# A change to a kernel

A Trainium2 kernel in raw Bass. Each change is traced through the code before it is run; then its result is given, and at the end why.

## The inputs

From the reference program:

~~~python
D_MODEL = 1024
BATCH = 1
SEQ = 2048
DEPTH = 1
MIX_WIDTH = D_MODEL
HGRN_WIDTH = D_MODEL // 2
HGRN_EXPAND = 128
HGRN_HEADS = HGRN_WIDTH // HGRN_EXPAND
HGRN_DV = HGRN_WIDTH // HGRN_HEADS
HGRN_CHUNK = 64
FOX_WIDTH = MIX_WIDTH - HGRN_WIDTH
FOX_HEAD_DIM = 64
FOX_HEADS = FOX_WIDTH // FOX_HEAD_DIM
Q_BLOCK = 128
D_FF = 4 * D_MODEL
NORM_EPS = 1e-6
SPLIT_SIZES = (HGRN_WIDTH, HGRN_WIDTH, HGRN_WIDTH, HGRN_WIDTH,
               FOX_WIDTH, FOX_WIDTH, FOX_WIDTH, FOX_HEADS)
IN_COLS = sum(SPLIT_SIZES)
SPLIT_POINTS = tuple(int(v) for v in np.cumsum(SPLIT_SIZES)[:-1])
kernel_name = "hymba_hgrn2_fox_hybrid"
_drawn_inputs = setup_inputs
def setup_inputs(seed: int = 0) -> dict:
    key = jax.random.key(seed)
    ks = jax.random.split(key, 12)
    f32 = jnp.float32
    x = jax.random.normal(ks[0], (BATCH, SEQ, D_MODEL), f32)
    lower_bounds = 0.1 * jax.random.normal(ks[1], (DEPTH, HGRN_WIDTH), f32)
    norm1_w = 1.0 + 0.02 * jax.random.normal(ks[2], (DEPTH, D_MODEL), f32)
    w_in = jax.random.normal(ks[3], (DEPTH, D_MODEL, IN_COLS), f32) * D_MODEL ** -0.5
    fox_f_bias = jax.random.uniform(ks[4], (DEPTH, FOX_HEADS), f32, minval=0.0, maxval=3.0)
    q_norm_w = 1.0 + 0.02 * jax.random.normal(ks[5], (DEPTH, FOX_HEAD_DIM), f32)
    k_norm_w = 1.0 + 0.02 * jax.random.normal(ks[6], (DEPTH, FOX_HEAD_DIM), f32)
    hgrn_norm_w = 1.0 + 0.02 * jax.random.normal(ks[7], (DEPTH, HGRN_DV), f32)
    w_out = jax.random.normal(ks[8], (DEPTH, MIX_WIDTH, D_MODEL), f32) * MIX_WIDTH ** -0.5
    norm2_w = 1.0 + 0.02 * jax.random.normal(ks[9], (DEPTH, D_MODEL), f32)
    w_up = jax.random.normal(ks[10], (DEPTH, D_MODEL, D_FF), f32) * D_MODEL ** -0.5
    w_down = jax.random.normal(ks[11], (DEPTH, D_FF, D_MODEL), f32) * D_FF ** -0.5
    return {"x": x, "lower_bounds": lower_bounds, "norm1_w": norm1_w, "w_in": w_in,
            "fox_f_bias": fox_f_bias, "q_norm_w": q_norm_w, "k_norm_w": k_norm_w,
            "hgrn_norm_w": hgrn_norm_w, "w_out": w_out, "norm2_w": norm2_w,
            "w_up": w_up, "w_down": w_down}
def setup_inputs(seed=0):
    import zlib
    import numpy as np
    out = dict(_drawn_inputs(seed))
    spreads = {}
    factors = {'q_norm_w': 8.0, 'k_norm_w': 8.0, 'hgrn_norm_w': 6.681, 'norm2_w': 3.372}
    for name, (base, spread) in spreads.items():
        noise = np.random.default_rng([zlib.crc32(name.encode()), seed]).standard_normal(out[name].shape)
        drawn = base * np.exp(spread * noise) if base else spread * noise
        out[name] = __import__('jax').numpy.asarray(drawn.astype(out[name].dtype))
    for name, factor in factors.items():
        out[name] = (out[name] * factor).astype(out[name].dtype)
    return out
~~~

## The kernel

This version passes the check below. Parts that the changes do not touch are left out, as marked.

~~~python
from contextlib import ExitStack
import concourse.bass as bass
from concourse import mybir
F32 = mybir.dt.float32
F32R = mybir.dt.float32r
ALU = mybir.AluOpType
ACT = mybir.ActivationFunctionType
AX = mybir.AxisListType
P = 128
BANK = 512
S = 2048
DM = 1024
DT = DM // P
TT = S // P
HH = 4
FH = 8
FD = 64
DFF = 4 * DM
EPS = 1e-6
NT = 5
V_, FQ_, FK_, FV_, G_ = range(NT)
# ... lines 22 to 31 left out
def place_under(nc, names, shapes):
    with ExitStack() as early:
        return [early.enter_context(nc.sbuf_tensor(name, shape, F32)) for name, shape in zip(names, shapes)]
def three_pass(nc, out, l_hi, l_lo, r_hi, r_lo, first, last):
    nc.tensor.matmul(out, l_hi, r_hi, start=first, stop=False)
    nc.tensor.matmul(out, l_hi, r_lo, start=False, stop=False)
    return nc.tensor.matmul(out, l_lo, r_hi, start=False, stop=last)
def constants(nc, ctx, inp):
    def sb(name, shape, dt=F32):
        return ctx.enter_context(nc.sbuf_tensor(name, shape, dt))
    c = {
        "ident": sb("ident", [P, P]),
        "neg_half": sb("neg_half", [P, FH]),
        "eps_dm": sb("eps_dm", [P, 1]),
        "eps_fd": sb("eps_fd", [P, FH]),
# ... lines 47 to 53 stand in the diff
    small_in = ctx.enter_context(nc.semaphore("small_in"))
    pool_step = ctx.enter_context(nc.semaphore("const_pool_step"))
    act_step = ctx.enter_context(nc.semaphore("const_act_step"))
    lb_step = ctx.enter_context(nc.semaphore("const_lb_step"))
    lb_work = sb("lb_work", [P, 3, HH])
    with nc.Block() as block:
        @block.sync
        def _(sp):
            with nc.allow_non_contiguous_dma(reason="512 values"):
                sp.dma_start(c["lb"][:], inp["lower_bounds"].rearrange("l (h p) -> p (l h)", p=P)).then_inc(small_in, 16)
            sp.dma_start(c["hgrn_w"][:], bcast(inp["hgrn_norm_w"], P)).then_inc(small_in, 16)
            sp.dma_start(c["qk_w"][:, 0, :], bcast(inp["q_norm_w"], FD)).then_inc(small_in, 16)
            sp.dma_start(c["qk_w"][:, 1, :], bcast(inp["k_norm_w"], FD)).then_inc(small_in, 16)
            sp.wait_ge(small_in, 64)
        @block.gpsimd
        def _(pool):
            nc.gpsimd.memset(c["neg_half"][:], -0.5)
            nc.gpsimd.memset(c["eps_dm"][:], DM * EPS)
            nc.gpsimd.memset(c["eps_fd"][:], FD * EPS)
            nc.gpsimd.memset(c["eps_p"][:], P * EPS)
            nc.gpsimd.memset(c["ident"][:], 0.0).then_inc(pool_step, 1)
            pool.wait_ge(pool_step, 1)
            nc.gpsimd.affine_select(out=c["ident"][:], in_=c["ident"][:], compare_op=ALU.not_equal, fill=1.0,
                                    base=0, pattern=[[-1, P]], channel_multiplier=1).then_inc(pool_step, 1)
            pool.wait_ge(pool_step, 2)
        @block.vector
        def _(dve):
            dve.wait_ge(small_in, 64)
            nc.vector.tensor_tensor(lb_work[:, 0, :], c["lb"][:], c["lb"][:], ALU.subtract).then_inc(lb_step, 1)
            nc.vector.tensor_scalar(c["qk_w"][:, 0, :], c["qk_w"][:, 0, :], -1.0, None, ALU.mult)
            nc.vector.tensor_scalar(c["qk_w"][:, 1, :], c["qk_w"][:, 1, :], float(FD) ** 0.5, None, ALU.mult)
            nc.vector.tensor_scalar(c["hgrn_w"][:], c["hgrn_w"][:], float(P) ** 0.5, None, ALU.mult)
            dve.wait_ge(act_step, 1)
            nc.vector.reciprocal(lb_work[:, 2, :], lb_work[:, 1, :]).then_inc(lb_step, 1)
            dve.wait_ge(lb_step, 2)
            nc.vector.tensor_tensor(lb_work[:, 0, :], lb_work[:, 1, :], lb_work[:, 2, :], ALU.mult).then_inc(lb_step, 1)
            dve.wait_ge(lb_step, 3)
            nc.vector.tensor_tensor(c["lb"][:], lb_work[:, 0, :], lb_work[:, 0, :], ALU.subtract).then_inc(lb_step, 1)
            dve.wait_ge(lb_step, 4)
            nc.vector.tensor_scalar(c["one_minus_lb"][:], c["lb"][:], -1.0, 1.0, ALU.mult, ALU.add).then_inc(lb_step, 1)
            dve.wait_ge(lb_step, 5)
        @block.scalar
        def _(act):
            act.wait_ge(lb_step, 1)
            nc.scalar.activation(lb_work[:, 1, :], lb_work[:, 0, :], ACT.Exp).then_inc(act_step, 1)
            act.wait_ge(act_step, 1)
# ... lines 100 to 106 stand in the diff
    COLS = [1024, 2048, 2560, 3072, 1536, 0, 512]
    FF = 3584
    raw_ring, x_ring = Ring(NRAW), Ring(2)
    def sem(name):
        return ctx.enter_context(nc.semaphore("p_" + name))
    x_in = [sem(f"x_in{k}") for k in range(2)]
    raw_in = [sem(f"raw_in{k}") for k in range(NRAW)]
    stored = [sem(f"stored{k}") for k in range(4)]
# ... lines 115 to 120 stand in the diff
    with ExitStack() as own:
        def sb(name, shape, dt=F32):
            return own.enter_context(nc.sbuf_tensor("p_" + name, shape, dt))
        ht_hi, ht_lo = sb("ht_hi", [P, DT, S], F32R), sb("ht_lo", [P, DT, S], F32R)
        w_hi = sb("w_hi", [P, NW, BANK], F32R)
        _, first_raw = place_under(nc, ["p_w_lo_low", "p_first_raw"], [[P, DT, BANK]] * 2)
        w_lo = sb("w_lo", [P, NW, BANK], F32R)
        raw = sb("raw", [P, NRAW, BANK])
        stage = sb("stage", [P, 4, BANK])
        xt = sb("xt", [P, 2, DM])
# ... lines 131 to 141 stand in the diff
        def raw_piece(m):
            return first_raw[:, m, :] if m < DT else raw[:, m % NRAW, :]
        def each_group(eng, body):
            with eng.Fori(0, 2) as i:
# ... lines 146 to 153 left out
        def _(sp):
            def load_x(t, slot):
                sp.dma_start(xt[:, slot, :], x_tiles[t]).then_inc(x_in[slot], 16)
# ... lines 157 to 162 left out
            sp.dma_start(w1[:], bcast(inp["norm1_w"], DM)).then_inc(w1_in, 16)
            for k in range(DT // 2):
                sp.dma_start(first_raw[:, 2 * k:2 * k + 2, :],
                             w_in[:, 2 * k:2 * k + 2, COLS[0]:COLS[0] + BANK]).then_inc(first_in[k], 16)
# ... lines 167 to 172 stand in the diff
                def body(i, j, last):
                    if ch == 0 and not (last and j >= 1):
# ... lines 175 to 180 left out
                    if ch < NT:
                        dst = tok_out[ch, 4 * i + j]
                    else:
                        dst = ch_out[ch - NT, i, :, j * BANK:(j + 1) * BANK]
                    sp.dma_start(dst, stage[:, j, :]).then_inc(stored[j], 16)
                if ch + 1 < CH:
# ... lines 187 to 194 stand in the diff
            def tile_rstd(t, slot):
                pool.wait_ge(squared, 2 * t + 2)
                nc.gpsimd.tensor_tensor(rstd[:, slot:slot + 1], ss[:, slot, 0:1], ss[:, slot, 1:2],
                                        ALU.add).then_inc(rstd_step, 1)
                pool.wait_ge(rstd_step, 3 * t + 1)
                nc.gpsimd.tensor_tensor(rstd[:, slot:slot + 1], rstd[:, slot:slot + 1], c["eps_dm"][:],
                                        ALU.add).then_inc(rstd_step, 1)
# ... lines 202 to 230 left out
        def _(act):
# ... lines 232 to 237 left out
            def tile_hi(t, slot):
                act.wait_ge(tp_ready, t + 1)
                nc.scalar.copy(ht_hi[:, :, bass.ds(t * P, P)], tpv[:, slot]).then_inc(ht_hi_done, 1)
            def cut_hi(m):
# ... lines 242 to 245 left out
                if m >= NW:
                    ch, d = divmod(m - NW, DT)
                    if d == DT - 1:
                        act.wait_ge(acc_ready, 16 * (ch + 1))
# ... lines 250 to 255 stand in the diff
            square_tile(0, 1)
            for m in (2, 3):
# ... lines 258 to 262 left out
            nc.scalar.copy(ff_hi[:], ff_raw[:]).then_inc(ffw_hi_done, 1)
            for ch in range(CH):
                def body(i, j, last):
                    n = 16 * ch + 4 * i + j
                    if ch == 0:
                        if not (last and j == 3):
                            tile_hi(4 * i + j + 1, (j + 1) % 2)
                        if not (last and j >= 2):
# ... lines 271 to 276 stand in the diff
                        act.wait_ge(banks_free, 4 + n)
                        nc.scalar.activation(work[:], acc[:, j, :],
# ... lines 279 to 281 left out
        def _(dve):
            def scale_tile(t, slot):
                dve.wait_ge(rstd_step, 3 * t + 3)
                nc.vector.scalar_tensor_tensor(xt[:, slot, :], xt[:, slot, :], rstd[:, slot:slot + 1], w1[:],
                                               ALU.mult, ALU.mult).then_inc(scaled, 1)
            def tile_lo(t, slot):
                dve.wait_ge(ht_hi_done, t + 1)
                nc.vector.tensor_tensor(ht_lo[:, :, bass.ds(t * P, P)], tpv[:, slot],
                                        ht_hi[:, :, bass.ds(t * P, P)].bitcast(F32), ALU.subtract).then_inc(ht_lo_done, 1)
# ... lines 291 to 296 stand in the diff
            dve.wait_ge(w1_scaled, 1)
# ... lines 298 to 304 left out
            for ch in range(CH):
                def body(i, j, last):
                    n = 16 * ch + 4 * i + j
                    if ch == 0:
                        if not (last and j == 3):
# ... lines 310 to 315 stand in the diff
                        k = n - 16 * FQ_
                        dve.wait_ge(act_out, k + 1)
                        nc.vector.tensor_reduce(qss[:, j % 2, :], work[:].rearrange("p (h e) -> p h e", h=FH),
# ... lines 319 to 326 stand in the diff
                        nc.vector.tensor_tensor(heads, src.rearrange("p (h e) -> p h e", h=FH),
                                                c["qk_w"][:, ch - FQ_:ch - FQ_ + 1, :].broadcast_to([P, FH, FD]),
                                                ALU.mult).then_inc(dve_step, 1)
                        dve.wait_ge(dve_step, k + 1)
                        dve.wait_ge(qk_rstd, 2 * k + 2)
                        nc.vector.tensor_tensor(heads, heads, qrs[:, j % 2, :].unsqueeze(2).broadcast_to([P, FH, FD]),
                                                ALU.mult).then_inc(banks_free, 1)
                    elif ch == G_:
                        k = n - 32
                        dve.wait_ge(act_out, 32 + n - 16 * G_ + 1)
                        nc.vector.tensor_tensor(dst, src, work[:], ALU.mult).then_inc(dve_step, 1)
                        dve.wait_ge(dve_step, 32 + n - 16 * G_ + 1)
# ... lines 339 to 350 left out
        def _(pe):
            def transpose_tile(t, slot):
                pe.wait_ge(scaled, t + 1)
                for d in range(DT):
                    last = nc.tensor.transpose(tpv[:, slot, d, :], xt[:, slot, d * P:(d + 1) * P], c["ident"][:])
                last.then_inc(tp_ready, 1)
            transpose_tile(0, 0)
            def token_major(ch, first):
                for t in range(TT):
                    tok = slice(t * P, (t + 1) * P)
                    if first:
                        if t + 1 < TT:
                            pe.wait_ge(ht_lo_done, t)
# ... lines 364 to 374 stand in the diff
                            pe.wait_ge(w_lo_done, DT * ch + d + 1)
                        m = three_pass(nc, acc[:, t % 4, :], ht_hi[:, d, tok], ht_lo[:, d, tok], w_hi[:, s, :],
                                       w_lo[:, s, :], d == 0, d == DT - 1)
# ... lines 378 to 383 stand in the diff
                    with pe.Fori(0, 4) as g:
                        pe.wait_ge(banks_free, 16 * ch + 4 * k + g + 1)
                        for d in range(DT):
# ... lines 387 to 389 left out
                            tok = bass.ds(g * BANK, BANK)
                            m = three_pass(nc, acc[:, g, :], w_hi[:, s, col], w_lo[:, s, col], ht_hi[:, d, tok],
# ... lines 392 to 401 stand in the diff
UN = BANK // P
def recurrence(nc, ctx, c, tok_in, ch_in, mix_out):
    def sem(name):
        return ctx.enter_context(nc.semaphore("r_" + name))
    q_in, f_in, v_in, g_in = ([sem(f"{n}_in{k}") for k in range(4)] for n in "qfvg")
    stored = [sem(f"stored{k}") for k in range(2)]
    (zeroed, blank_done, mask_step, masks_done, k_done, lnf_done, b_done, eb_done, d_done, e_done, ql_done, kl_done, a_ready, pm_done,
     kdt_ready, kdt_done, kdv_ready, s_done, o_ready, osq_done, orstd, fin) = (sem(n) for n in (
         "zeroed", "blank_done", "mask_step", "masks_done", "k_done", "lnf_done", "b_done", "eb_done", "d_done", "e_done", "ql_done",
         "kl_done", "a_ready", "pm_done", "kdt_ready", "kdt_done", "kdv_ready", "s_done", "o_ready",
         "osq_done", "orstd", "fin"))
    with ExitStack() as own:
        def sb(name, shape, dt=F32):
            return own.enter_context(nc.sbuf_tensor("r_" + name, shape, dt))
        def ps(name, shape):
            return own.enter_context(nc.psum_tensor("r_" + name, shape, F32))
# ... lines 418 to 431 left out
        mix = sb("mix", [P, 2, UN, P])
# ... lines 433 to 435 left out
        block = own.enter_context(nc.Block())
# ... lines 437 to 465 left out
        def _(sp):
            def load(h, u):
                sp.dma_start(q[:, u, :], ch_in[0, h, :, u * BANK:(u + 1) * BANK]).then_inc(q_in[u], 16)
                sp.dma_start(f[:, u, :], ch_in[1, h, :, u * BANK:(u + 1) * BANK]).then_inc(f_in[u], 16)
                for dst, group, done in ((v, V_, v_in), (g, G_, g_in)):
                    src = tok_in[group, u * UN:(u + 1) * UN, :, bass.ds(h * P, P)].rearrange("t p e -> p t e")
                    sp.dma_start(dst[:, u], src).then_inc(done[u], 16)
            def prologue():
                for u in range(3):
                    load(0, u)
            def unit(h, u):
                sp.wait_ge(fin, 16 * h + 4 * u + 4)
                dst = mix_out[u * UN:(u + 1) * UN, :, bass.ds(h * P, P)].rearrange("t p e -> p t e")
                sp.dma_start(dst, mix[:, u % 2]).then_inc(stored[u % 2], 16)
                if not (isinstance(h, int) and u > 0):
                    load(*nxt(h, u, 3))
            each_head(sp, prologue, unit, lambda h: None)
            for n in range(2):
                sp.wait_ge(stored[n], 16 * 2 * HH)
# ... lines 485 to 505 left out
                nc.gpsimd.tensor_copy(mask[:, LV, :], c["ident"][:]).then_inc(mask_step, 1)
# ... lines 507 to 727 left out
QG = KB // 4
SW = 2 * BANK
FAR = 2.0 ** 100
# ... lines 731 to 733 left out
    def next(self):
        return Head(self.n + 1, 1 - self.slot, self.half + self.slot)
# ... lines 736 to 742 left out
S_RING, T_RING, LAG = 3, 4, 3
S_ITEMS = sum(len(tile_parts(i)) for i in range(KB))
T_ITEMS = sum(4 * g + 4 for g in range(QG))
PREP = 3 * QG
RING = T_ITEMS + PREP + QG
assert RING % T_RING == 0 and S_ITEMS % S_RING == 0
def head_order(first=False, last=False, tail=False):
# ... lines 750 to 755 left out
        before = [(1, tg - 1, kb) for kb in range(4 * tg)] if g == 0 else blocks_of((g - 2) % QG)
# ... lines 757 to 760 left out
        for k, block in enumerate(blocks):
# ... lines 762 to 788 left out
        order += delayed
# ... lines 790 to 802 stand in the diff
    stored = [sem(f"stored{n}") for n in range(2)]
    with ExitStack() as own:
        def sb(name, shape, dt=F32):
            return own.enter_context(nc.sbuf_tensor("a_" + name, shape, dt))
        def ps(name, shape):
            return own.enter_context(nc.psum_tensor("a_" + name, shape, F32))
        kst, q1, q2 = (sb(n, [P, 2, S], F32R) for n in ("kst", "q1", "q2"))
        vcat = sb("vcat", [P, 2, KB, P], F32R)
        cb = sb("cb", [P, 2, S])
        qraw, kraw, vraw = (sb(n, [P, KB, FD]) for n in ("qraw", "kraw", "vraw"))
        kcat, qcat1, qcat2 = (sb(n, [P, KB, 2, FD], F32R) for n in ("kcat", "qcat1", "qcat2"))
        p = sb("p", [P, 2, 4, S])
        pt_hi, pt_lo = sb("pt_hi", [P, 4, BANK], F32R), sb("pt_lo", [P, 4, BANK], F32R)
        ot = sb("ot", [P, BANK])
        stage = sb("stage", [P, 2, KB, FD])
        low = sb("low", [P, KB, 6])
# ... lines 819 to 835 stand in the diff
            eng.wait_ge(counter, count)
            ops.tensor_tensor(lo, raw[:], hi.bitcast(F32), ALU.subtract).then_inc(done, 1)
        def cut_k(eng, ops, counter, count):
            cut_pair(eng, ops, kraw, kcat[:, :, 0, :], kcat[:, :, 1, :], counter, count, k_cut)
        def cut_q(eng, ops, counter, count):
            ops.tensor_copy(qcat1[:, :, 1, :], qraw[:]).then_inc(q_cut, 1)
            cut_pair(eng, ops, qraw, qcat1[:, :, 0, :], qcat2[:, :, 0, :], counter, count, q_cut)
            ops.tensor_tensor(qcat2[:, :, 1, :], qraw[:], qcat1[:, :, 0, :].bitcast(F32), ALU.subtract).then_inc(q_cut, 1)
        def cut_v(eng, ops, h, counter, count):
            cut_pair(eng, ops, vraw, vcat[:, h.slot, :, 0:FD], vcat[:, h.slot, :, FD:P], counter, count, v_cut)
# ... lines 846 to 848 left out
        def unit_out(act, h, u, slot, ring):
            act.wait_ge(t_ready, ring + 1)
            nc.scalar.copy(unit_places(h, u)[1], t_ps[slot][:]).then_inc(u_out, 1)
        def unit_in(pe, h, u, slot):
            cat, _, tiles = unit_places(h, u)
            if u == 0:
                pe.wait_ge(k_cut, h.n + 1)
            elif u == QG:
                pe.wait_ge(q_cut, 3 * (h.n + 1))
            for k, t in enumerate(tiles):
                m = nc.tensor.matmul(t_ps[slot][:, k * P:(k + 1) * P], cat[:, t].rearrange("p two e -> p (two e)"), ident_r[:],
# ... lines 860 to 950 stand in the diff
                after = order is TAIL
# ... lines 952 to 954 left out
                self.fold = 0 if first else QG * h.n - 2
                self.prep = PREP * h.n + (0 if after else PREP)
                self.ring = self.block + self.prep + self.fold
                self.slot = (0 if first else -KB - 2) + (0 if after else PREP)
                self.recent = (["prep"] * T_RING if first else ring_kinds(before))[-T_RING:]
# ... lines 960 to 979 left out
        def _(sp):
            def run(h, order, at):
                if order is FIRST or order is MIDDLE:
                    if order is MIDDLE:
                        wait_alone(sp, v_cut, h.n + 1, passed_sp)
                        load(sp, h.next())
                        wait_alone(sp, scored, at.score, passed_sp)
                    load_gate(sp, h.next())
                if order is not FIRST:
                    b = h.last()
# ... lines 990 to 995 stand in the diff
        @block.gpsimd
        def _(pool):
            def run(h, order, at):
                if order is FIRST or order is MIDDLE:
                    m = h.next()
                    counts = [3 * h.n + 1, 3 * h.n + 2, 3 * h.n + 3]
                    wait_alone(pool, t_ready, at.ring, passed_pool)
                    wait_alone(pool, k_in, 16 * (m.n + 1), passed_pool)
                    cut_k(pool, nc.gpsimd, hi_done, counts[0])
                    wait_alone(pool, q_in, 16 * (m.n + 1), passed_pool)
                    cut_q(pool, nc.gpsimd, hi_done, counts[1])
                    wait_alone(pool, v_in, 16 * (m.n + 1), passed_pool)
# ... lines 1008 to 1013 stand in the diff
            def run(h, order, at):
                ring = blocks = products = 0
                for item in order:
                    kind, slot = item[0], (at.slot + ring) % T_RING
                    if kind == "step" and order is not FIRST:
                        act.wait_ge(fin, QG * h.n + item[1] - QG + 1)
                    elif kind == "exp":
                        i = item[1]
                        n = len(tile_parts(i)) - 1
                        act.wait_ge(scored, at.score + last_item(i))
                        row = p[:, i // 4 % 2, i % 4, 0:(i + 1) * P]
                        nc.scalar.activation(row, row, ACT.Exp, scale=-1.0, bias=low[:, i, n:n + 1],
                                             accum_out=total[:, i // 4, i % 4:i % 4 + 1]).then_inc(p_ready, 1)
# ... lines 1027 to 1029 left out
                    elif kind == "block":
                        _, _, g, kb = item
# ... lines 1032 to 1039 left out
                    elif kind == "copy":
                        act.wait_ge(pv_done, at.product + products)
                        act.wait_ge(t_ready, at.ring + ring)
# ... lines 1043 to 1048 stand in the diff
            def run(h, order, at):
                ring = blocks = folds = s = 0
                for item in order:
                    kind, slot = item[0], (at.slot + ring) % T_RING
# ... lines 1053 to 1056 left out
                    elif kind == "score":
                        _, i, part = item
# ... lines 1059 to 1071 left out
                    elif kind == "block":
                        _, _, g, kb = item
                        j0 = queries(g, kb)
                        dve.wait_ge(t_hi, at.block + blocks + 1)
                        nc.vector.tensor_tensor(pt_lo[:, blocks % 4, j0:], t_ps[slot][:, j0:],
                                                pt_hi[:, blocks % 4, j0:].bitcast(F32), ALU.subtract).then_inc(t_lo, 1)
                        ring, blocks = ring + 1, blocks + 1
                    elif kind == "fold":
                        _, before, g = item
                        o = owner(h, before)
                        dve.wait_ge(p_ready, KB * o.n + 4 * g + 4)
                        nc.vector.reciprocal(recip[:, g, :], total[:, g, :]).then_inc(recip_done, 1)
                        dve.wait_ge(recip_done, at.fold + folds + 1)
                        dve.wait_ge(t_ready, at.ring + ring + 1)
                        if g == 0:
                            dve.wait_ge(stored[o.slot], 16 * o.half)
                        nc.vector.tensor_tensor(stage[:, o.slot, 4 * g:4 * g + 4, :],
# ... lines 1089 to 1094 stand in the diff
            bank_read = {"block": t_lo, "prep": u_out, "fold": fin}
            def run(h, order, at):
                s = products = folds = blocks = 0
                units = list(at.recent)
                for item in order:
                    kind, slot = item[0], (at.slot + len(units)) % T_RING
                    if kind in bank_read:
                        old = units[-T_RING]
                        count = units[T_RING:].count(old) - units[-T_RING:].count(old) + 1
                        pe.wait_ge(bank_read[old], {"block": at.block, "prep": at.prep, "fold": at.fold}[old] + count)
                        units.append(kind)
                    if kind == "score":
                        _, i, part = item
# ... lines 1108 to 1121 left out
                    elif kind == "block":
                        _, before, g, kb = item
# ... lines 1124 to 1126 left out
                            m = nc.tensor.transpose(t_ps[slot][:, j * P:(j + 1) * P], p[:, g % 2, j, kb * P:(kb + 1) * P], c["ident"][:])
                        m.then_inc(t_ready, 1)
                        blocks += 1
                    elif kind == "product":
                        _, before, g, kb = item
# ... lines 1132 to 1143 left out
                    elif kind == "fold":
                        _, before, g = item
                        pe.wait_ge(o_copied, QG * owner(h, before).n + g + 1)
                        for j in range(4):
# ... lines 1148 to 1153 stand in the diff
FT = BANK // P
CW = DM // BANK
def mix_and_mlp(nc, ctx, c, inp, mix_in, out):
    NRAW = 4
    PIECES = FC * 16
# ... lines 1159 to 1161 left out
    def sem(name):
        return ctx.enter_context(nc.semaphore("m_" + name))
# ... lines 1164 to 1173 left out
    with ExitStack() as own:
        def sb(name, shape, dt=F32):
            return own.enter_context(nc.sbuf_tensor("m_" + name, shape, dt))
        ht_hi = sb("ht_hi", [P, DT, HT * P], F32R)
        out_raw, = place_under(nc, ["m_out_raw"], [[P, DT, DM]])
        ht_lo = sb("ht_lo", [P, DT, HT * P], F32R)
# ... lines 1180 to 1199 left out
        block = own.enter_context(nc.Block())
# ... lines 1201 to 1430 left out
        def _(pe):
            def turn(src, dst):
                for d in range(DT):
                    m = nc.tensor.transpose(dst[:, d, :], src[:, d * P:(d + 1) * P], c["ident"][:])
# ... lines 1435 to 1445 left out
            for half in range(2):
# ... lines 1447 to 1465 left out
                def chunk(f, last):
                    first = isinstance(f, int) and f == 0
                    for k in range(8):
# ... lines 1469 to 1478 left out
                        tok, hid = slice(k // 4 * BANK, (k // 4 + 1) * BANK), slice(k % 4 * P, k % 4 * P + P)
# ... lines 1480 to 1485 left out
                    for t in range(HT):
                        tok = slice(t * P, (t + 1) * P)
                        for k in range(CW):
# ... lines 1489 to 1492 left out
                            for i in range(FT):
# ... lines 1494 to 1496 left out
                                m = three_pass(nc, down_ps[:, (2 * t + k) % 4, :], u_hi[:, i, tok], u_lo[:, i, tok],
# ... lines 1498 to 1500 left out
def build(nc, inp, out):
    with ExitStack() as ctx:
        c = constants(nc, ctx, inp)
        tok = nc.dram_tensor("tok_major", (NT, TT, P, BANK), F32, kind="Internal").ap()
# ... lines 1505 to 1513 stand in the diff
def kernel(**inputs):
# ... lines 1515 to 1527 left out
~~~

## The check

Each version is built for the chip and then run in the instruction-level simulator with its race detector on. The run must end, and the outputs must be finite and agree with the reference within bounds. A version can fail by a data race, a semaphore race, a deadlock, NaN or inf, wrong values, a read of memory that it has not written, or a refusal by the build. The simulator fills memory that was never written with NaN and refuses most reads of bytes that still belong to an earlier tile.

## Change 1, to the kernel above

~~~diff
--- before.py
+++ after.py
@@ -47,7 +47,6 @@
         "eps_p": sb("eps_p", [P, 1]),
         "lb": sb("lb", [P, HH]),
         "one_minus_lb": sb("one_minus_lb", [P, HH]),
-        "ff_logit": sb("ff_logit", [P, TT, FH]),
         "hgrn_w": sb("hgrn_w", [P, P]),
         "qk_w": sb("qk_w", [P, 2, FD]),
     }
@@ -100,7 +99,7 @@
     return c
 def bcast(row, n):
     return bass.AP(tensor=row.tensor, offset=row.offset, ap=[[0, P], [1, n]])
-def project(nc, ctx, c, inp, tok_out, ch_out):
+def project(nc, ctx, c, inp, tok_out, ch_out, cum_out):
     NW = 16
     NRAW = 2
     CH = 7
@@ -115,6 +114,7 @@
     first_in = [sem(f"first_in{k}") for k in range(DT // 2)]
     w1_in, ff_in, squared, rstd_step, scaled, tp_ready = (sem(n) for n in ("w1_in", "ff_in", "squared", "rstd_step", "scaled", "tp_ready"))
     ht_hi_done, ht_lo_done, w_hi_done, w_lo_done, w_used = (sem(n) for n in ("ht_hi", "ht_lo", "w_hi", "w_lo", "w_used"))
+    bias_in, ff_ready, gate_act, gate_dve, cum_stored = (sem(n) for n in ("bias_in", "ff_ready", "gate_act", "gate_dve", "cum_stored"))
     ffw_hi_done, ffw_lo_done, w1_scaled = sem("ffw_hi"), sem("ffw_lo"), sem("w1_scaled")
     acc_ready, banks_free, act_out, summed, qk_rstd, dve_step = (
         sem(n) for n in ("acc_ready", "banks_free", "act_out", "summed", "qk_rstd", "dve_step"))
@@ -131,11 +131,14 @@
         w1 = sb("w1", [P, DM])
         work = sb("work", [P, BANK])
         ff_raw, ff_hi, ff_lo = sb("ff_raw", [P, DT, FH]), sb("ff_hi", [P, DT, FH], F32R), sb("ff_lo", [P, DT, FH], F32R)
+        f_bias, one = sb("f_bias", [FH, 1]), sb("one", [FH, 1])
+        gate = xt[0:FH].rearrange("h a b -> h (a b)")
         ss, rstd = sb("ss", [P, 2, 2]), sb("rstd", [P, 2])
         qss, qrs = sb("qss", [P, 2, FH]), sb("qrs", [P, 2, FH])
         acc = own.enter_context(nc.psum_tensor("p_acc", [P, 4, BANK], F32))
         tp = own.enter_context(nc.psum_tensor("p_tp", [P, 4, BANK], F32))
         tpv = tp[:].rearrange("p (u b) (d t) -> p u (b d) t", u=2, t=P)
+        gate_ps = tp[0:FH].rearrange("h a b -> h (a b)")
         x_tiles = inp["x"].rearrange("b (t p) d -> (b t) p d", p=P)
         w_in = inp["w_in"].rearrange("l (d p) n -> p (l d) n", p=P)
         block = own.enter_context(nc.Block())
@@ -167,6 +170,8 @@
                 if k == 0:
                     load_x(1, 1)
             sp.dma_start(ff_raw[:], w_in[:, :, FF:FF + FH]).then_inc(ff_in, 16)
+            with nc.allow_non_contiguous_dma(reason="8 values"):
+                sp.dma_start(f_bias[:], inp["fox_f_bias"].rearrange("l h -> h l")).then_inc(bias_in, 16)
             sp.wait_ge(tp_ready, 1)
             load_x(2, 0)
             for ch in range(CH):
@@ -187,8 +192,12 @@
                     for m in range(NRAW):
                         load_piece(8 * (ch + 1) + m)
                 each_group(sp, body)
+                if ch == NT:
+                    sp.wait_ge(gate_dve, 5)
+                    sp.dma_start(cum_out, gate).then_inc(cum_stored, 16)
             for j in range(4):
                 sp.wait_ge(stored[j], 16 * 4 * CH)
+            sp.wait_ge(cum_stored, 16)
         @block.gpsimd
         def _(pool):
             steps = [0]
@@ -250,6 +259,13 @@
                     else:
                         act.wait_ge(w_used, (DT - 1) * ch + d + 1)
                 nc.scalar.copy(w_hi[:, m % NW, :], raw_piece(m)).then_inc(w_hi_done, 1)
+            def log_sigmoid():
+                act.wait_ge(gate_dve, 1)
+                nc.scalar.activation(gate_ps, gate, ACT.Abs).then_inc(gate_act, 1)
+                act.wait_ge(gate_act, 1)
+                nc.scalar.activation(gate_ps, gate_ps, ACT.Exp, scale=-1.0).then_inc(gate_act, 1)
+                act.wait_ge(gate_act, 2)
+                nc.scalar.activation(gate_ps, gate_ps, ACT.Ln, bias=1.0).then_inc(gate_act, 1)
             square_tile(0, 0)
             for m in (0, 1):
                 cut_hi(m)
@@ -271,6 +287,8 @@
                             square_tile(i + (j + 2) // 4, (j + 2) % 4)
                     for m in piece_beside(ch, i, j):
                         cut_hi(m)
+                    if ch == NT and isinstance(i, int) and i == 2 and j == 0:
+                        log_sigmoid()
                     k = {FQ_: 0, FK_: 1, G_: 2, CH - 1: 3}.get(ch)
                     if k is not None:
                         act.wait_ge(acc_ready, n + 1)
@@ -291,6 +309,18 @@
             def cut_lo(m):
                 dve.wait_ge(w_hi_done, m + 1)
                 nc.vector.tensor_tensor(w_lo[:, m, :], raw_piece(m), w_hi[:, m, :].bitcast(F32), ALU.subtract).then_inc(w_lo_done, 1)
+            def gate_logits():
+                dve.wait_ge(bias_in, 16)
+                dve.wait_ge(ff_ready, 1)
+                nc.vector.tensor_scalar(gate, gate_ps, f_bias[:, 0:1], None, ALU.add).then_inc(gate_dve, 1)
+            def gate_sums():
+                dve.wait_ge(gate_act, 3)
+                nc.vector.tensor_scalar(gate, gate, 0.0, None, ALU.min).then_inc(gate_dve, 1)
+                dve.wait_ge(gate_dve, 2)
+                nc.vector.tensor_tensor(gate, gate, gate_ps, ALU.subtract).then_inc(gate_dve, 1)
+                nc.vector.memset(one[:], 1.0).then_inc(gate_dve, 1)
+                dve.wait_ge(gate_dve, 4)
+                nc.vector.tensor_tensor_scan(gate, one[:, 0:1].broadcast_to([FH, S]), gate, 0.0, ALU.mult, ALU.add).then_inc(gate_dve, 1)
             dve.sem_inc(banks_free, 4)
             dve.wait_ge(w1_in, 16)
             nc.vector.tensor_scalar(w1[:], w1[:], float(DM) ** 0.5, None, ALU.mult).then_inc(w1_scaled, 1)
@@ -310,6 +340,10 @@
                             tile_lo(4 * i + j + 1, (j + 1) % 2)
                         if not (last and j >= 2):
                             scale_tile(4 * i + j + 2, j % 2)
+                    if ch == NT and isinstance(i, int) and i == 2 and j == 0:
+                        gate_logits()
+                    if ch == NT and isinstance(i, int) and i == 3 and j == 0:
+                        gate_sums()
                     dve.wait_ge(acc_ready, n + 1)
                     src, dst = acc[:, j, :], stage[:, j, :]
                     if ch in (FQ_, FK_):
@@ -319,8 +353,6 @@
                                                 AX.X, ALU.add).then_inc(summed, 1)
                     dve.wait_ge(stored[j], 16 * (4 * ch + i))
                     if ch in (V_, FV_):
-                        if ch == FV_:
-                            nc.vector.tensor_copy(c["ff_logit"][:, 4 * i + j, :], tp[:, j, 0:FH])
                         nc.vector.tensor_copy(dst, src).then_inc(banks_free, 1)
                     elif ch in (FQ_, FK_):
                         heads = dst.rearrange("p (h e) -> p h e", h=FH)
@@ -364,11 +396,6 @@
                             transpose_tile(t + 1, (t + 1) % 2)
                         pe.wait_ge(ht_lo_done, t + 1)
                     pe.wait_ge(banks_free, 16 * ch + t + 1)
-                    if isinstance(ch, int) and ch == FV_:
-                        pe.wait_ge(ffw_lo_done, 1)
-                        for d in range(DT):
-                            three_pass(nc, tp[:, t % 4, 0:FH], ht_hi[:, d, tok], ht_lo[:, d, tok], ff_hi[:, d, :],
-                                       ff_lo[:, d, :], d == 0, d == DT - 1)
                     for d in range(DT):
                         s = DT * (ch % 2) + d
                         if t == 0:
@@ -378,6 +405,14 @@
                         if t == TT - 1 and d < DT - 1:
                             m.then_inc(w_used, 1)
                     m.then_inc(acc_ready, 1)
+            def forget_logits():
+                pe.wait_ge(ffw_lo_done, 1)
+                for g in range(4):
+                    tok = slice(g * BANK, (g + 1) * BANK)
+                    for d in range(DT):
+                        m = three_pass(nc, tp[0:FH, g, :], ff_hi[:, d, :], ff_lo[:, d, :], ht_hi[:, d, tok], ht_lo[:, d, tok],
+                                       d == 0, d == DT - 1)
+                m.then_inc(ff_ready, 1)
             def channel_major(ch):
                 for k in range(4):
                     col = slice(k * P, (k + 1) * P)
@@ -392,10 +427,9 @@
                                            ht_lo[:, d, tok], d == 0, d == DT - 1)
                         m.then_inc(acc_ready, 1)
             token_major(0, True)
-            with pe.Fori(1, FV_) as ch:
+            with pe.Fori(1, NT) as ch:
                 token_major(ch, False)
-            token_major(FV_, False)
-            token_major(G_, False)
+            forget_logits()
             channel_major(NT)
             channel_major(NT + 1)
 LV = 7
@@ -790,13 +824,13 @@
     return order
 def ring_kinds(order):
     return [item[0] for item in order if item[0] in ("block", "prep", "fold")]
-def attention(nc, ctx, c, inp, tok_in, cum_dram, mix_out):
+def attention(nc, ctx, c, tok_in, cum_in, mix_out):
     def sem(name):
         return ctx.enter_context(nc.semaphore("a_" + name))
-    names = ("bias_in", "gate_dve", "gate_act", "gate_pe", "gate_pool", "cum_stored", "consts_done", "q_in", "k_in", "v_in",
+    names = ("mask_step", "consts_done", "q_in", "k_in", "v_in",
              "s_ready", "scored", "p_ready", "t_ready", "t_hi", "t_lo", "u_out", "hi_done", "k_cut", "q_cut", "v_cut",
              "pv_done", "o_copied", "fin", "recip_done")
-    (bias_in, gate_dve, gate_act, gate_pe, gate_pool, cum_stored, consts_done, q_in, k_in, v_in, s_ready, scored, p_ready,
+    (mask_step, consts_done, q_in, k_in, v_in, s_ready, scored, p_ready,
      t_ready, t_hi, t_lo, u_out, hi_done, k_cut, q_cut, v_cut, pv_done, o_copied, fin, recip_done) = (sem(n) for n in names)
     passed_dve, passed_pool, passed_sp = sem("passed_dve"), sem("passed_pool"), sem("passed_sp")
     cb_in = [sem(f"cb_in{n}") for n in range(2)]
@@ -819,17 +853,14 @@
         total, recip = sb("total", [P, QG, 4]), sb("recip", [P, QG, 4])
         ident_r, beyond_r, beyond = sb("ident_r", [P, P], F32R), sb("beyond_r", [P, P], F32R), sb("beyond", [P, P])
         fold = sb("fold", [P, FD])
-        bias = sb("bias", [P, FH])
-        gx, gy, gz, prefix, gi = sb("gx", [P, P]), sb("gy", [P, P]), sb("gz", [P, P]), sb("prefix", [P, P]), sb("gi", [P, P], mybir.dt.int32)
         s_ps = [ps(f"s{n}", [P, BANK]) for n in range(S_RING)]
         t_ps = [ps(f"t{n}", [P, BANK]) for n in range(T_RING)]
         o_ps = ps("o", [P, BANK])
-        own_block = own.enter_context(ExitStack())
         def load(sp, h):
             for dst, group, done in ((kraw, FK_, k_in), (qraw, FQ_, q_in), (vraw, FV_, v_in)):
                 sp.dma_start(dst[:], tok_in[group, :, :, bass.ds(h.n * FD, FD)].rearrange("t p e -> p t e")).then_inc(done, 16)
         def load_gate(sp, h):
-            row = cum_dram[bass.ds(h.n, 1), :].partition_broadcast(P)
+            row = cum_in[bass.ds(h.n, 1), :].partition_broadcast(P)
             sp.dma_start(cb[:, h.slot:h.slot + 1, :], row).then_inc(cb_in[h.slot], 16)
         def cut_pair(eng, ops, raw, hi, lo, counter, count, done):
             ops.tensor_copy(hi, raw[:]).then_inc(counter, 1)
@@ -860,91 +891,7 @@
                                      start=True, stop=True)
             m.then_inc(t_ready, 1)
         first_head = Head(0, 0, 0)
-        with nc.Block() as block:
-            @block.sync
-            def _(sp):
-                sp.dma_start(bias[:], bcast(inp["fox_f_bias"], FH)).then_inc(bias_in, 16)
-                load(sp, first_head)
-                sp.wait_ge(gate_dve, 8)
-                for t in range(TT):
-                    sp.dma_start(cum_dram[:, t * P:(t + 1) * P], gz[t * FH:(t + 1) * FH, :]).then_inc(cum_stored, 16)
-                sp.wait_ge(cum_stored, 16 * TT)
-                load_gate(sp, first_head)
-                sp.wait_ge(k_cut, 1)
-                sp.wait_ge(q_cut, 3)
-                sp.wait_ge(v_cut, 1)
-                load(sp, first_head.next())
-            @block.gpsimd
-            def _(pool):
-                nc.gpsimd.iota(gi[:], pattern=[[1, P]], base=0, channel_multiplier=-1).then_inc(gate_pool, 1)
-                nc.gpsimd.memset(beyond[:], 0.0).then_inc(gate_pool, 1)
-                pool.wait_ge(gate_pool, 2)
-                nc.gpsimd.affine_select(out=beyond[:], in_=beyond[:], compare_op=ALU.is_ge, fill=FAR, base=0,
-                                        pattern=[[-1, P]], channel_multiplier=1).then_inc(gate_pool, 1)
-                pool.wait_ge(consts_done, 3)
-                nc.gpsimd.affine_select(out=prefix[:], in_=prefix[:], compare_op=ALU.is_gt, fill=0.0, base=0,
-                                        pattern=[[1, P]], channel_multiplier=-1).then_inc(gate_pool, 1)
-                pool.wait_ge(gate_pool, 4)
-            @block.scalar
-            def _(act):
-                act.wait_ge(gate_dve, 1)
-                nc.scalar.activation(gy[:], gx[:], ACT.Abs).then_inc(gate_act, 1)
-                act.wait_ge(gate_act, 1)
-                nc.scalar.activation(gy[:], gy[:], ACT.Exp, scale=-1.0).then_inc(gate_act, 1)
-                act.wait_ge(gate_act, 2)
-                nc.scalar.activation(gy[:], gy[:], ACT.Ln, bias=1.0).then_inc(gate_act, 1)
-                act.wait_ge(gate_act, 3)
-                for u in range(PREP):
-                    unit_out(act, first_head, u, u % T_RING, u)
-                act.wait_ge(u_out, PREP)
-            @block.vector
-            def _(dve):
-                xv = gx[:].rearrange("p (t h) -> p t h", h=FH)
-                dve.wait_ge(bias_in, 16)
-                nc.vector.tensor_tensor(xv, c["ff_logit"][:], bias[:].unsqueeze(1).broadcast_to([P, TT, FH]),
-                                        ALU.add).then_inc(gate_dve, 1)
-                nc.vector.tensor_copy(ident_r[:], c["ident"][:]).then_inc(consts_done, 1)
-                nc.vector.tensor_tensor(fold[:], c["ident"][:, 0:FD], c["ident"][:, FD:P], ALU.add)
-                dve.wait_ge(gate_pool, 1)
-                nc.vector.tensor_scalar(gi[:], gi[:], FH - 1, None, ALU.bitwise_and).then_inc(consts_done, 1)
-                dve.wait_ge(consts_done, 2)
-                nc.vector.tensor_scalar(prefix[:], gi[:], 0.0, None, ALU.is_equal).then_inc(consts_done, 1)
-                dve.wait_ge(gate_pool, 3)
-                nc.vector.tensor_copy(beyond_r[:], beyond[:])
-                dve.wait_ge(k_in, 16)
-                cut_k(dve, nc.vector, consts_done, 4)
-                dve.wait_ge(gate_act, 3)
-                nc.vector.tensor_scalar(gx[:], gx[:], 0.0, None, ALU.min).then_inc(gate_dve, 1)
-                dve.wait_ge(gate_dve, 2)
-                nc.vector.tensor_tensor(gx[:], gx[:], gy[:], ALU.subtract).then_inc(gate_dve, 1)
-                nc.vector.memset(gz[:], 1.0).then_inc(gate_dve, 1)
-                dve.wait_ge(gate_pe, 1)
-                dve.wait_ge(gate_dve, 4)
-                nc.vector.tensor_tensor_scan(gy[:], gz[:], s_ps[0][:, 0:P], 0.0, ALU.mult, ALU.add).then_inc(gate_dve, 1)
-                dve.wait_ge(gate_pe, 2)
-                dve.wait_ge(gate_dve, 5)
-                nc.vector.tensor_copy(gx[:, 0:1], s_ps[1][:, 0:1]).then_inc(gate_dve, 1)
-                dve.wait_ge(gate_dve, 6)
-                nc.vector.tensor_scalar(gz[:], gy[:], gx[:, 0:1], None, ALU.add).then_inc(gate_dve, 2)
-                dve.wait_ge(q_in, 16)
-                cut_q(dve, nc.vector, consts_done, 5)
-                dve.wait_ge(v_in, 16)
-                cut_v(dve, nc.vector, first_head, consts_done, 6)
-                dve.wait_ge(gate_dve, 8)
-            @block.tensor
-            def _(pe):
-                pe.wait_ge(gate_dve, 3)
-                nc.tensor.transpose(s_ps[0][:, 0:P], gx[:], c["ident"][:]).then_inc(gate_pe, 1)
-                pe.wait_ge(consts_done, 3)
-                for u in range(T_RING):
-                    unit_in(pe, first_head, u, u)
-                pe.wait_ge(gate_dve, 5)
-                pe.wait_ge(gate_pool, 4)
-                nc.tensor.matmul(s_ps[1][:, 0:1], prefix[:], gy[:, P - 1:P], start=True, stop=True).then_inc(gate_pe, 1)
-                for u in range(T_RING, PREP):
-                    pe.wait_ge(u_out, u + 1 - T_RING)
-                    unit_in(pe, first_head, u, u % T_RING)
-        block = own_block.enter_context(nc.Block())
+        block = own.enter_context(nc.Block())
         class At:
             def __init__(self, h, order, before):
                 first = before is None
@@ -990,6 +937,10 @@
                     wait_alone(sp, fin, QG * h.n, passed_sp)
                     sp.dma_start(mix_out[:, :, bass.ds(b.n * FD + FH * FD, FD)].rearrange("t p e -> p t e"),
                                  stage[:, b.slot]).then_inc(stored[b.slot], 16)
+            load(sp, first_head)
+            load_gate(sp, first_head)
+            sp.wait_ge(v_cut, 1)
+            load(sp, first_head.next())
             each_head(sp, run)
             for n in range(2):
                 sp.wait_ge(stored[n], 16 * FH // 2)
@@ -1008,6 +959,11 @@
                     if order is MIDDLE:
                         wait_alone(pool, pv_done, T_ITEMS * h.n, passed_pool)
                     cut_v(pool, nc.gpsimd, m, hi_done, counts[2])
+            nc.gpsimd.memset(beyond[:], 0.0).then_inc(mask_step, 1)
+            pool.wait_ge(mask_step, 1)
+            nc.gpsimd.affine_select(out=beyond[:], in_=beyond[:], compare_op=ALU.is_ge, fill=FAR, base=0,
+                                    pattern=[[-1, P]], channel_multiplier=1).then_inc(mask_step, 1)
+            pool.wait_ge(v_cut, 1)
             each_head(pool, run)
         @block.scalar
         def _(act):
@@ -1043,6 +999,8 @@
                         nc.scalar.copy(ot[:], o_ps[:]).then_inc(o_copied, 1)
                     elif kind == "fold":
                         ring += 1
+            for u in range(PREP):
+                unit_out(act, first_head, u, u % T_RING, u)
             each_head(act, run)
         @block.vector
         def _(dve):
@@ -1089,6 +1047,16 @@
                                                 t_ps[slot][:, 0:4 * FD].rearrange("p (j e) -> p j e", e=FD),
                                                 recip[:, g, :].unsqueeze(2).broadcast_to([P, 4, FD]), ALU.mult).then_inc(fin, 1)
                         ring, folds = ring + 1, folds + 1
+            nc.vector.tensor_copy(ident_r[:], c["ident"][:]).then_inc(consts_done, 1)
+            dve.wait_ge(k_in, 16)
+            cut_k(dve, nc.vector, hi_done, 1)
+            dve.wait_ge(q_in, 16)
+            cut_q(dve, nc.vector, hi_done, 2)
+            dve.wait_ge(mask_step, 2)
+            nc.vector.tensor_copy(beyond_r[:], beyond[:]).then_inc(consts_done, 1)
+            nc.vector.tensor_tensor(fold[:], c["ident"][:, 0:FD], c["ident"][:, FD:P], ALU.add).then_inc(consts_done, 1)
+            dve.wait_ge(v_in, 16)
+            cut_v(dve, nc.vector, first_head, hi_done, 3)
             each_head(dve, run)
         @block.tensor
         def _(pe):
@@ -1148,6 +1116,12 @@
                             m = nc.tensor.matmul(t_ps[slot][:, j * FD:(j + 1) * FD], ot[:, j * P:(j + 1) * P], fold[:],
                                                  start=True, stop=True)
                         m.then_inc(t_ready, 1)
+            pe.wait_ge(consts_done, 1)
+            for u in range(PREP):
+                if u >= T_RING:
+                    pe.wait_ge(u_out, u + 1 - T_RING)
+                unit_in(pe, first_head, u, u % T_RING)
+            pe.wait_ge(consts_done, 3)
             each_head(pe, run)
 HT = TT // 2
 FC = DFF // BANK
@@ -1505,9 +1479,9 @@
         chan = nc.dram_tensor("chan_major", (2, HH, P, S), F32, kind="Internal").ap()
         cum = nc.dram_tensor("cum_gates", (FH, S), F32, kind="Internal").ap()
         mix = nc.dram_tensor("mixed", (TT, P, DM), F32, kind="Internal").ap()
-        project(nc, ctx, c, inp, tok, chan)
+        project(nc, ctx, c, inp, tok, chan, cum)
         recurrence(nc, ctx, c, tok, chan, mix)
-        attention(nc, ctx, c, inp, tok, cum, mix)
+        attention(nc, ctx, c, tok, cum, mix)
         mix_and_mlp(nc, ctx, c, inp, mix, out)
 _INS = ["x", "lower_bounds", "norm1_w", "w_in", "fox_f_bias", "q_norm_w", "k_norm_w", "hgrn_norm_w", "w_out",
         "norm2_w", "w_up", "w_down"]
~~~

### Trace

1. The hunks, in order.
- `constants`: drops `ff_logit` (512 bytes per partition).
- `project` signature: gains `cum_out`; five new semaphores.
- `project` buffers: `f_bias` and `one` [8,1]; `gate` views `xt[0:8]` as [8,2048]; `gate_ps` views `tp[0:8]`, four banks.
- sync: bias load; the `cum_out` store after chunk 5; a wait on `cum_stored`.
- scalar: `log_sigmoid` at ch 5, i 2, j 0.
- vector: `gate_logits` at i 2 and `gate_sums` at i 3; the `ff_logit` copies go.
- tensor: the logit matmuls leave `token_major` for `forget_logits`; the loop becomes `Fori(1, NT)`.
- `attention`: the preliminary block, its gate tensors and six semaphores go; `mask_step` comes; head-0 preparation moves to the front of the main block's streams, and its cuts now count on `hi_done`.
- `build`: arguments follow.

2. Space and shapes. `constants` loses 512 bytes and `project` gains two 4-byte tensors, so even padded growth is below what was freed. `xt` holds 2*1024 fp32 per partition, which is exactly S. `tp` holds 4*512, also S. Attention only shrinks.

3. `forget_logits`. Stationary `ff_hi[:, d, :]` is [128,8] and moving `ht_hi[:, d, tok]` is [128,512], so the output is [8,512], one bank each for g = 0..3. Each bank is one group with start at d = 0. Could `tp` still be in use? `tile_hi` reads it, then `tile_lo` waits `ht_hi_done` and increments `ht_lo_done`. The last trip of chunk 0 has `pe.wait_ge(ht_lo_done, t + 1)` with t = 15, so all 16 tiles were read. Transposes of `xt` precede this on PE too. The weights are covered by `pe.wait_ge(ffw_lo_done, 1)`.

4. The PE loop. `Fori(1, NT)` runs ch 1, 2, 3, 4, the same chunks as before. The slots use `DT * (ch % 2) + d` and the waits `DT * ch + d + 1`, both already expressions of a loop variable for ch 1 and 2. The removed branch was the only printed one that needed a static `FV_`. `w_used` increments are unchanged in number.

5. Gate chain. `gate_logits` waits `bias_in` 16 and `ff_ready` 1, writes `gate`, and sets `gate_dve` to 1. Scalar waits 1, runs Abs, Exp and Ln into `gate_ps` with waits at 1 and 2, ending at `gate_act` 3. `gate_sums` waits 3; min takes `gate_dve` to 2; after its wait, subtract takes it to 3 and memset to 4; wait 4; scan takes it to 5. Sync waits 5 and stores [8,2048] into `cum` (8, S). Each read of a fresh value has a wait. The formula is min(x,0) - ln(1+exp(-|x|)), as in the removed code, then a running sum from 0. PE writes `acc` meanwhile, in other banks than `tp`.

6. Can that chain hang? PE runs `forget_logits` before `channel_major(5)`, hence before vector can pass n = 87 of chunk 5 and reach i = 2. Scalar stops at `gate_dve` 1, after its cuts at that same position, and vector gets there from earlier `acc_ready` values. Sync waits for 5 only after the chunk-5 body has handled group 3, after vector passed i = 3, j = 0. The trips of `each_group` beyond `Fori(0, 2)` are left out; the conditions name integers 2 and 3, which fits four stores per slot per chunk (`16 * 4 * CH`). No cycle shows.

7. Attention start, constants. `ident_r` sets `consts_done` 1, and PE waits 1 before `unit_in`. `beyond` is memset, waited for, and selected, giving `mask_step` 2; vector waits for 2 before `beyond_r`. `fold` makes `consts_done` 3, and PE waits 3 before `each_head`. `unit_in` and `unit_out` run u = 0..11; PE reuses a bank at u >= 4 after `u_out` reaches u - 3. That closes.

8. Attention start, loads. Sync waits only `v_cut` 1 before `load(sp, first_head.next())` overwrites the raw tiles. Are k and q cuts over? They stand earlier on VectorE, whose queue the Trainium skill's PSUM page calls strict FIFO. `q_cut` and `k_cut` are incremented by instructions ahead of the `v_cut` one. The printed `MIDDLE` path also reloads on `v_cut` alone. This is one wait in place of the removed three, and gives no firm fault.

9. `hi_done`. `cut_pair` does `ops.tensor_copy(hi, raw[:]).then_inc(counter, 1)`, then `eng.wait_ge(counter, count)`, then `ops.tensor_tensor(lo, raw[:], hi.bitcast(F32), ALU.subtract)`. Before the change the prologue counted on `consts_done` (4, 5, 6), and `hi_done` belonged to gpsimd. Now vector runs `cut_k(dve, nc.vector, hi_done, 1)`, `cut_q(..., 2)` and `cut_v(..., 3)`. Vector values: 1, 2, 3, each matching its wait. After `v_cut` 1, `hi_done` is 3.

10. What does gpsimd wait for afterwards? Its line is unchanged: `counts = [3 * h.n + 1, 3 * h.n + 2, 3 * h.n + 3]`. Is h.n 0 in `FIRST`? `first_head = Head(0, 0, 0)`, `m = h.next()` is head 1, and the load wait is `16 * (m.n + 1)` = 32, matching the second load. So the counts are 1, 2, 3 while the semaphore already stands at 3. `cut_k` copies into `kcat[:, :, 0, :]` and will raise it to 4, but the wait asks for 1 and passes at once. The subtract then reads `kcat[:, :, 0, :]` with nothing waiting for the copy that writes it. `cut_q` asks for 2 when 5 is needed, `cut_v` for 3 when 6 is needed. At a middle head, h.n = 3, gpsimd asks for 10, 11, 12, but the copies bring 13, 14, 15. The shortfall is three for every head.

11. Could something else order the copy and subtract? Between them stands only that wait; `wait_alone` for `t_ready` and `k_in` comes before the copy. `pool.wait_ge(v_cut, 1)` makes it worse: it ensures `hi_done` is already 3. The Trainium skill's GPSIMD page says completion does not hold back the next Pool instruction; its stale-read case concerns partitions of different cores, and here each core reads its own, so the silicon might still give right values. But there is no completion wait for a race detector to credit.

12. Is it a semaphore race instead? Vector's three increments all precede `v_cut` 1, which gpsimd waits for, and gpsimd's come later, so the two engines' increments are ordered. The wait is well defined but stale, leaving the memory accesses unordered.

13. Weighing. The `project` gate work and constants close on their waits; the `v_cut`-only reload is a lesser doubt. The stale `hi_done` waits occur on every schedule, first in `cut_k` for head 1. The forecast is a data race on `kcat` between gpsimd's copy and its subtract; passing would need the detector to accept same-engine order.

Verdict before the run: it fails with a data race (chance of passing: 7 in 100).

### Result

The version failed with a data race.

~~~text
RaceCondition: Single-core race (core 0)
READ(a_kcat) without proper synchronization with prior op WRITE(a_kcat) which is Pool instruction #464, but this READ is only synchronized with Pool instructions through #463.
Prior Instruction I-7804 :  PL TensorCopy out=[dt.float32r@a_kcat_set:[[2048, 128], [128, 16], [1, 64]]] in=[dt.float32@a_kraw_set:[[1024, 128], [1, 1024]]]  update:S[a_hi_done]++1
Current Instruction I-7806 :  PL TensorTensor wait:S[a_hi_done]>=1 out=[dt.float32r@a_kcat_set+64:[[2048, 128], [128, 16], [1, 64]]] in=[dt.float32@a_kraw_set:[[1024, 128], [1, 1024]], dt.float32@a_kcat_set:[[2048, 128], [128, 16], [1, 64]]] op=AluOpType.subtract  update:S[a_k_cut]++1
~~~

## Trying a fix

Step 10 found it: TensorCopy I-7804, Pool #464, writes `a_kcat`; TensorTensor I-7806 waits only `a_hi_done>=1`, already met, hence cover through #463. The `counts` line must add VectorE's three increments for all three cuts; renumbering there keeps the change's shared counter.

~~~diff
--- before.py
+++ after.py
@@ -950,5 +950,5 @@
                 if order is FIRST or order is MIDDLE:
                     m = h.next()
-                    counts = [3 * h.n + 1, 3 * h.n + 2, 3 * h.n + 3]
+                    counts = [3 * h.n + 4, 3 * h.n + 5, 3 * h.n + 6]
                     wait_alone(pool, t_ready, at.ring, passed_pool)
                     wait_alone(pool, k_in, 16 * (m.n + 1), passed_pool)
~~~

GpSimd enters with `hi_done` at 3, and each head adds three, so 4, 5, 6 for head 1 and `3 * h.n + 4` onward later name exactly the copy before each subtract. All are reachable, so no deadlock, and no memory is added. The remaining risk is a left-out wait: PE and ScalarE now enter `each_head` without the old block's barrier, so a first score or product could race on `kst`, `q1` or `vcat`. That is the smaller weight. Chance of passing: 82 in 100.

The patched version passed the check.

The pass confirms, in the simulator and not on a chip, that exact thresholds order each copy before its subtract, and the risk named for left-out waits did not show. The patch cures the fault: the waits for 4, 5 and 6 cannot pass before the matching Pool copy. It gives up no overlap that the program may rightly use and no part of the change. A separate semaphore for VectorE's three cuts of head 0 would also serve.

## Why change 1 failed

The rule comes from the message and the code: for the check, a Pool read of bytes that an earlier Pool instruction wrote must be covered by a wait that cannot pass before that write has completed, or by an explicit drain.

Before the change VectorE's head-0 cuts counted on `consts_done`, so Pool alone raised `hi_done` and its thresholds were exact.

For the chip the case is unclear: each Q7 core reads what it wrote itself, while the GPSIMD page's stale reads concern a different core's partitions. Not run on a chip.

The trace in hindsight. Steps 9 and 10 decided it, and both hold. Step 10 took h.n = 0 for the first Pool pass although `each_head` is not printed; the message's wait of `hi_done` for 1 confirms it. Step 6 rested partly on the left-out trips of `each_group`. The patched version's pass, as far as the simulator goes, settles the doubts of steps 6 and 8; it keeps the `v_cut`-only reload. Step 11's caution about silicon stays open.

To carry over. When a change makes a second engine increment a semaphore that an existing loop waits on by absolute count, recompute each of the loop's thresholds from the new starting value. That is enough where the second engine's increments are all ordered before the loop's, as `pool.wait_ge(v_cut, 1)` orders them here; otherwise order the two engines' increments with further waits, or give the engines separate semaphores. A threshold left too low can pass before the write that it stands for.
